# A change to a kernel

A Trainium2 kernel in raw Bass. Each change is traced through the code before it is run; then its result is given, and at the end why.

## The inputs

From the reference program:

~~~python
D_MODEL = 1024
BATCH = 1
SEQ = 512
DEPTH = 2
GRID_W = 64
CTX_LEN = 256
EPS = 1e-6
N_MOD = 6
POOL_GROUPS = 4
POOL_GDIM = D_MODEL // 16
POOL_DIM = POOL_GROUPS * POOL_GDIM
POOL_WINDOWS = (2, 4, 8, 16)
SSD_HEADS = 4
SSD_HEAD_DIM = 64
SSD_INNER = SSD_HEADS * SSD_HEAD_DIM
SSD_GROUPS = 2
SSD_STATE = 64
SSD_CONV = 5
SSD_CHUNK = 128
SSD_DIRS = 2
SSD_XBC = SSD_INNER + 2 * SSD_GROUPS * SSD_STATE
SSD_PROJ = SSD_INNER + SSD_XBC + SSD_DIRS * SSD_HEADS
ATTN_HEADS = 4
ATTN_KV_HEADS = 2
HEAD_DIM = 128
ATTN_REP = ATTN_HEADS // ATTN_KV_HEADS
ATTN_DIM = ATTN_HEADS * HEAD_DIM
KV_DIM = ATTN_KV_HEADS * HEAD_DIM
ATTN_PROJ = ATTN_DIM + 2 * KV_DIM
Q_BLOCK = 128
ROPE_THETA = 10000.0
D_MIX = POOL_DIM + SSD_INNER + ATTN_DIM
D_IN = POOL_DIM + SSD_PROJ + ATTN_PROJ
D_FF = -(-(8 * D_MODEL) // (3 * 256)) * 256
kernel_name = 'hybrid_pool_ssd_gqa_dit_block'
_drawn_inputs = setup_inputs
def setup_inputs(seed: int = 0) -> dict:
    key = jax.random.key(seed)
    ks = jax.random.split(key, 24)
    f32 = jnp.float32
    def nrm(k, shape, scale):
        return jax.random.normal(k, shape, f32) * scale
    dt0 = jnp.exp(jax.random.uniform(ks[13], (DEPTH, SSD_DIRS, SSD_HEADS), f32, math.log(1e-3), math.log(1e-1)))
    return {
        'x': nrm(ks[0], (BATCH, SEQ, D_MODEL), 1.0),
        'c': nrm(ks[1], (BATCH, D_MODEL), 1.0),
        'ctx': nrm(ks[2], (BATCH, CTX_LEN, D_MODEL), 1.0),
        'c_ctx': nrm(ks[3], (D_MODEL,), 1.0),
        'norm1_w': 1.0 + nrm(ks[4], (DEPTH, D_MODEL), 0.05),
        'norm2_w': 1.0 + nrm(ks[5], (DEPTH, D_MODEL), 0.05),
        'w_mod': nrm(ks[6], (DEPTH, D_MODEL, N_MOD * D_MODEL), 0.5 * D_MODEL ** -0.5),
        'b_mod': nrm(ks[7], (DEPTH, N_MOD * D_MODEL), 0.02),
        'w_in': nrm(ks[8], (DEPTH, D_MODEL, D_IN), D_MODEL ** -0.5),
        'pool_w': nrm(ks[9], (DEPTH, POOL_GROUPS, POOL_GDIM, POOL_GDIM), POOL_GDIM ** -0.5),
        'pool_scale': 1.0 + nrm(ks[10], (DEPTH, POOL_DIM), 0.1),
        'conv_w': nrm(ks[11], (DEPTH, SSD_CONV, SSD_XBC), SSD_CONV ** -0.5),
        'conv_b': nrm(ks[12], (DEPTH, SSD_XBC), 0.02),
        'dt_bias': dt0 + jnp.log(-jnp.expm1(-dt0)),
        'a_log': jnp.log(jax.random.uniform(ks[14], (DEPTH, SSD_DIRS, SSD_HEADS), f32, 1.0, 16.0)),
        'd_skip': 1.0 + nrm(ks[15], (DEPTH, SSD_DIRS, SSD_HEADS), 0.1),
        'ssd_norm_w': 1.0 + nrm(ks[16], (DEPTH, SSD_INNER), 0.05),
        'q_norm_w': 1.0 + nrm(ks[17], (DEPTH, HEAD_DIM), 0.05),
        'k_norm_w': 1.0 + nrm(ks[18], (DEPTH, HEAD_DIM), 0.05),
        'w_out': nrm(ks[19], (DEPTH, D_MIX, D_MODEL), D_MIX ** -0.5),
        'w1': nrm(ks[20], (DEPTH, D_MODEL, D_FF), D_MODEL ** -0.5),
        'w3': nrm(ks[21], (DEPTH, D_MODEL, D_FF), D_MODEL ** -0.5),
        'w2': nrm(ks[22], (DEPTH, D_FF, D_MODEL), D_FF ** -0.5),
    }
def setup_inputs(seed=0):
    import zlib
    import numpy as np
    out = dict(_drawn_inputs(seed))
    spreads = {}
    factors = {'ctx': 4.852,
     'norm1_w': 3.055,
     'pool_scale': 2.761,
     'conv_b': 8.0,
     'd_skip': 8.0,
     'ssd_norm_w': 5.096,
     'q_norm_w': 8.0,
     'k_norm_w': 8.0}
    for name, (base, spread) in spreads.items():
        noise = np.random.default_rng([zlib.crc32(name.encode()), seed]).standard_normal(out[name].shape)
        drawn = base * np.exp(spread * noise) if base else spread * noise
        out[name] = jnp.asarray(drawn.astype(out[name].dtype))
    for name, factor in factors.items():
        out[name] = (out[name] * factor).astype(out[name].dtype)
    return out
~~~

## The kernel

This version passes the check below. Parts that the changes do not touch are left out, as marked.

~~~python
from contextlib import ExitStack
import numpy as np
import concourse.bass as bass
from concourse import mybir
ALU = mybir.AluOpType
ACT = mybir.ActivationFunctionType
F32 = mybir.dt.float32
F32R = mybir.dt.float32r
AX_X = mybir.AxisListType.X
P = 128
D = 1024
KC = D // P
CTX, SEQ = 256, 512
T = CTX + SEQ
TT = T // P
# ... lines 16 to 21 left out
HEADS = 4
HD_SSD = 64
DIRS = 2
ATT_HEADS, KV_HEADS, HEAD_DIM = 4, 2, 128
D_FF = 2816
OFF_POOL, OFF_Z, OFF_XBC, OFF_TOK = 0, 256, 512, 1024
N_DT = DIRS * HEADS
# ... lines 29 to 47 left out
STEPS = TT - 1
INCS = dict(
    sq_ready=KC, acc_ready=KC - 2, acc_last=1, ss_ready=1, root_ready=1, rstd_ready=1, rstd_pe=1, rstd_out=1, t_ready=KC, h_hi_ready=KC,
    h_lo_ready=KC, xp_hi_ready=KC, xp_lo_ready=KC, xp_used=KC - 1, xbc_ready=5, pads_zero=10, count_used=2, pooled_ready=2, qksq_ready=3, qkss_ready=3,
    qkrt_ready=3, qkn_ready=3, rope_s_ready=6, qk_ready=3, dt_in=1, dt_exp=2, a_ready=1, cs_pe=1, cs_ready=3,
# ... lines 53 to 59 stand in the diff
    j = np.arange(P)
    ident = np.eye(P)
    le = (j[:, None] <= j[None, :]).astype(np.float64)
    ge = (j[:, None] >= j[None, :]).astype(np.float64)
# ... lines 64 to 85 left out
class OwnOrder:
    def __init__(self, sem):
        self.sem, self.n, self.i, self.per, self.base = sem, 0, None, 0, 0
# ... lines 89 to 93 left out
    def mark(self, ins):
        ins.then_inc(self.sem, 1)
        self.n += 1
        return self.n if self.i is None else self.i * self.per + self.n
def hybrid_kernel(nc, x, c, ctx, c_ctx, norm1_w, norm2_w, w_mod, b_mod, w_in, pool_w, pool_scale, conv_w,
                  conv_b, dt_bias, a_log, d_skip, ssd_norm_w, q_norm_w, k_norm_w, w_out, w1, w3, w2,
                  table, count, out):
    with ExitStack() as stack:
# ... lines 102 to 106 left out
        def put(name, shape, dt=F32, at=None):
            size = 4 * int(np.prod(shape[1:]))
            if at is None:
# ... lines 110 to 141 left out
        cs_tok = put("cs_tok", [P, DIRS, TT, HEADS])
# ... lines 143 to 200 left out
        e_in = put("e_in", [P, DIRS, HEADS, P], at=S0 + 9216)
        e_cum = put("e_cum", [P, HEADS, P], at=S0 + 13312)
        g_mask = put("g_mask", [P, DIRS, 2, P], at=S0 + 17408)
        x_dt = put("x_dt", [P, DIRS, 256], at=S0 + 19456)
# ... lines 205 to 207 left out
        h_prev = put("h_prev", [P, TT, 256], at=M0)
        c_both = put("c_both", [P, 2, T], at=M0 + 4 * TT * 256)
        banks = stack.enter_context(nc.psum_tensor("banks", [P, 8, 512], F32))
        flat = banks[:, :, :].rearrange("p b n -> p (b n)")
        def sem(name):
            return stack.enter_context(nc.semaphore(name))
# ... lines 214 to 270 left out
        p_ready = sem("p_ready")
        pv_pe, pv_out = sem("pv_pe"), sem("pv_out")
        g_pe, cb_pe = sem("g_pe"), sem("cb_pe")
        gm_ready = sem("gm_ready")
# ... lines 275 to 281 stand in the diff
        y_pe, y_out = sem("y_pe"), sem("y_out")
        gz_ready = sem("gz_ready")
        gsq_ready = sem("gsq_ready")
        gss_pe = sem("gss_pe")
# ... lines 286 to 309 left out
        for l in range(DEPTH):
            n = tile_base[l] + N_FEAT + N_TOK + N_OUT
            ub, db = [], []
            for f in FF_BLOCKS:
                ub.append(n)
                db.append(n + 2 * f)
                n += 2 * f + KC
            up_base.append(ub)
            down_base.append(db)
# ... lines 319 to 342 left out
        turn_of = {q: k for k, q in enumerate(ORDER)}
# ... lines 344 to 352 left out
        for k, slab in enumerate([(q, kc) for q in ORDER[:2] for kc in range(KC)] + [s for n in sorted(slabs_behind) for s in slabs_behind[n]]):
# ... lines 354 to 365 left out
        def mixer_events(l):
            fwd, bwd = list(range(TT)), [1, 0, 5, 4, 3, 2]
            chunks = list(range(TT)) if l < DEPTH - 1 else list(range(2, TT))
            states = [("state", k, ((fwd[k], fwd[k + 1]), (bwd[k], bwd[k + 1]))) for k in range(STEPS)]
            ev = [("tr", "x", 0), ("tr", "x", 1), ("tr", "b", 0), ("tr", "k", 0), ("tr", "k", 1), ("cs",), ("q23", 0),
                  ("pool", 0), ("pool", 1), ("q23", 1), ("tr", "q", 0)]
            ev += states[:1] + [("q23", 2)] + states[1:2] + [("q23", 3)]
            states = states[2:]
            units = []
            for h in range(ATT_HEADS):
                if l < DEPTH - 1:
                    units.append((h, -1))
                units += [(h, t) for t in range(SEQ // P)]
            gates = []
            for ft in range(2):
                gates += [("gz", ft), ("gs", ft)]
            gates += [("gr",)] + [("gi", r) for r in range(len(gate_rounds(l)))]
            early = [("mh", j) for j in range(INCS["m_early"])]
# ... lines 384 to 389 stand in the diff
                    ev.append(("S", u, units[u]))
                if 2 <= u < len(units) + 2:
                    ev.append(("trP", u - 2, units[u - 2]))
                if u < len(units):
                    ev.append(("exp", u, units[u]))
                if u >= 3:
                    ev.append(("PV", u - 3, units[u - 3]))
                gate_now = not todo and last_c is None
# ... lines 398 to 404 stand in the diff
                    ev.append(("ssd", last_c))
# ... lines 406 to 414 stand in the diff
            assert not todo and last_c is None and not states and not gates and not early
            return ev, units, two_buffers
        def gate_rounds(l):
            cols = [(ft, t) for ft in range(2) for t in range(lat0(l) // P, TT)]
# ... lines 419 to 421 left out
        def score_bank(u, two_buffers):
            return 4 if u >= two_buffers and (u - two_buffers) % 2 == 0 else 0
        block = stack.enter_context(nc.Block())
        @block.sync
        def _(sp):
            def vector_rows(l):
                for dst, n, src in (
# ... lines 429 to 432 left out
                ):
                    sp.dma_start(vrows[l][dst:dst + n, :], src).then_inc(vrows_landed[l], 16)
# ... lines 435 to 447 left out
            def load_tile(slot, need_lo, src, n_k, width):
                if need_lo is not None:
                    sp.wait_ge(lo_ready, need_lo)
                dst = raw[slot][:, 0:n_k * width].rearrange("p (k n) -> p k n", k=n_k)
                sp.dma_start(dst, src).then_inc(raw_landed[slot], 16)
            def cols(w, l, col, width=P, k0=0, n_k=KC):
                return w[l].rearrange("(k p) n -> p k n", p=P)[:, k0:k0 + n_k, bass.ds(col, width)]
            def small_parameters():
                def bcast(dst, src):
                    sp.dma_start(dst, src.partition_broadcast(P)).then_inc(small_landed, 16)
# ... lines 458 to 474 left out
            for l in range(DEPTH):
# ... lines 476 to 487 left out
                for n in range(N_TOK):
# ... lines 489 to 491 left out
                    dst = raw[N % 4][:, 0:4 * width].rearrange("p (k n) -> p k n", k=4)
                    if st == 0:
                        sp.dma_start(dst[:, :, 256:264], cols(w_in, l, OFF_TOK, N_DT, 4 * half, 4)).then_inc(dt_landed[half], 16)
                    sp.dma_start(dst[:, :, 0:256], cols(w_in, l, TOK_COLS[st], 256, 4 * half, 4)).then_inc(raw_landed[N % 4], 16)
# ... lines 496 to 500 left out
                for g in range(2):
                    for d in range(DIRS):
                        sp.dma_start(c_both[64 * d:64 * d + 64, g, lat0(l):T], c_T[64 * g:64 * g + 64, g, lat0(l):T]).then_inc(c_both_landed, 16)
                for n in range(N_OUT):
                    N = base + N_FEAT + N_TOK + n
                    load_tile(n % 4, N - 3, cols(w_out, l, n * P), KC, P)
                f0 = 0
                if l == 0:
                    sp.wait_ge(y_pe, INCS["y_pe"])
# ... lines 510 to 537 left out
        def _(pool):
# ... lines 539 to 557 left out
            for l in range(DEPTH):
# ... lines 559 to 575 left out
                for ft in range(2):
# ... lines 577 to 588 left out
                    link(pool.tensor_tensor(win_a[0:64, w0:w1_], win_a[0:64, w0:w1_], inv_n[0:64, w0:w1_], ALU.mult))
                    pool.tensor_tensor(win_a[64:P, w0:w1_], win_b[64:P, w0:w1_], inv_n[64:P, w0:w1_], ALU.mult).then_inc(count_used, 1)
# ... lines 591 to 593 left out
                def rotary_sine(seq):
# ... lines 595 to 603 left out
                    for half in range(2):
                        pool.tensor_tensor(tv[:, :, half, :], xv[:, :, 1 - half, :], sv[:, :, half, :], ALU.mult)\
# ... lines 606 to 608 left out
                ev, units, two_buffers = mixer_events(l)
                n_st = n_y = 0
                for e in ev:
                    if e == ("q23", 2):
                        rotary_sine(2)
                    elif e[0] == "state":
# ... lines 615 to 620 left out
                        for d in range(DIRS):
                            cc = e[2][d][0]
                            ins = pool.tensor_tensor(x_w[:, n_st % 2, d, :].rearrange("p (h q) -> p h q", h=HEADS),
                                                     x_tok[:, cc, :].rearrange("p (h q) -> p h q", h=HEADS),
                                                     w_state[:, d, cc, :].unsqueeze(2).to_broadcast([P, HEADS, HD_SSD]), ALU.mult)
                        ins.then_inc(xw_ready, 1)
                        if n_st == 1:
# ... lines 628 to 631 left out
                            for d in range(DIRS):
                                pool.memset(h_prev[64 * d:64 * d + 64, d, :], 0.0).then_inc(pads_zero, 1)
                            pool.wait_ge(pads_zero, l * INCS["pads_zero"] + 10)
                        n_st += 1
                    elif e[0] == "ssd":
                        cc = e[1]
                        if n_y:
                            pool.wait_ge(y_pe, l * INCS["y_pe"] + n_y)
                        else:
                            pool.wait_ge(st_pe, l * INCS["st_pe"] + STEPS)
                            pool.wait_ge(c_both_landed, 64 * (l + 1))
                        for d in range(DIRS):
                            pool.tensor_tensor(x_dt[:, d, :].rearrange("p (h q) -> p h q", h=HEADS),
                                               x_tok[:, cc, :].rearrange("p (h q) -> p h q", h=HEADS),
# ... lines 646 to 659 stand in the diff
        def _(act):
            own = OwnOrder(s_act)
            def link(ins):
# ... lines 663 to 694 left out
            def mean_root(n, r0):
                act.wait_ge(ss_ready, n * INCS["ss_ready"] + 1)
                act.activation(rstd[:, r0 // P:TT], banks[:, 5, r0 // P:TT] if n else rstd[:, 0:TT], ACT.Sqrt, bias=eps[:, 0:1], scale=1.0 / D).then_inc(root_ready, 1)
            def scaled_hi(n, j, sp_):
                for a, b in sp_:
                    ins = act.activation(h_hi[:, j, a:b], x_res[:, j, a:b], ACT.Copy,
                                         scale=gain[n // 2][:, n % 2, 0 if a == CTX else 1, j:j + 1])
# ... lines 702 to 705 left out
            def first_gate(l, sp_):
                act.wait_ge(pair_free[0], pair_use(up_base[l][0]) + 1)
                for a, b in sp_:
                    g = 0 if a == CTX else 1
                    ins = act.activation(silu_a[:, a:b], silu_a[:, a:b], ACT.Silu, bias=shift_out[:, 0, g:g + 1])
                ins.then_inc(first_silu, 1)
            def norm(l, which, sp_, first):
                n = 2 * l + which
                r0 = sp_[0][0]
                def chunk(j):
                    act.wait_ge(t_ready, n * INCS["t_ready"] + j + 1)
                    for a, b in sp_:
                        g = 0 if a == CTX else 1
                        m = own.mark(act.activation(nrm[:, j % 2, a:b], nrm[:, j % 2, a:b], ACT.Identity,
                                                    bias=mods[l][:, 3 * which, g, j:j + 1], scale=gain[l][:, which, g, j:j + 1]))
# ... lines 721 to 765 left out
            for l in range(DEPTH):
# ... lines 767 to 783 left out
                for n in range(N_FEAT):
                    N = base + n
# ... lines 786 to 789 left out
                    if n == 4 and l == 0:
                        vectors(1)
                        act.wait_ge(small_landed, 16 * 9 * DEPTH)
                        for k in range(DEPTH):
                            act.activation(neg_a[k][:, :], neg_a[k][:, :], ACT.Exp).then_inc(small_act, 1)
# ... lines 795 to 802 left out
                def head_root(seq):
                    h0 = 2 * tok_from(l, 2) if seq else 0
                    act.wait_ge(qkss_ready, l * INCS["qkss_ready"] + seq + 1)
                    act.activation(qk_rt[:, seq, h0:12], qk_ss[:, seq, h0:12], ACT.Sqrt, bias=eps[:, 0:1],
                                   scale=1.0 / HEAD_DIM).then_inc(qkrt_ready, 1)
                for n in range(N_TOK):
                    N = base + N_FEAT + n
# ... lines 810 to 818 left out
                    for t in range(t0, TT):
# ... lines 820 to 825 left out
                        dst = v_tok[:, t, :] if st == 1 else qk[:, (2, None, 0, 1)[st], t, :]
                        act.activation(dst, banks[:, t, 0:256], ACT.Copy).then_inc(tok_free, 1)
# ... lines 828 to 836 left out
                    if st == 1:
                        act.wait_ge(dt_in, l * INCS["dt_in"] + 1)
                        act.activation(dt_n[:, :, :], dt_n[:, :, :], ACT.Exp).then_inc(dt_exp, 1)
                        act.wait_ge(dt_exp, l * INCS["dt_exp"] + 1)
                        act.activation(dt_n[:, :, :], dt_n[:, :, :], ACT.Ln, bias=ones[:, 0:1]).then_inc(dt_exp, 1)
                ev, units, two_buffers = mixer_events(l)
# ... lines 843 to 850 left out
                for e in ev:
                    if e == ("q23", 0):
                        head_root(2)
                    elif e[0] == "tr":
# ... lines 855 to 862 left out
                        else:
                            act.activation(q_T[:, e[2] % 2, CTX:T], src, ACT.Copy, scale=float(HEAD_DIM) ** -0.5).then_inc(trA_out, 1)
                        nA += 1
                    elif e[0] == "cs":
                        act.wait_ge(cs_pe, l * INCS["cs_pe"] + 1)
                        act.activation(decay[:, :, :, :].rearrange("p d c h -> p (d c h)"), banks[:, 7, 48:96], ACT.Exp).then_inc(cs_ready, 1)
                        act.activation(decay_all[:, :, :].rearrange("p c h -> p (c h)"), banks[:, 7, 96:144], ACT.Exp).then_inc(cs_ready, 1)
                        act.activation(cs_tok[:, :, :, :].rearrange("p d c h -> p (d c h)"), banks[:, 7, 0:48], ACT.Copy).then_inc(cs_ready, 1)
                    elif e[0] == "pool":
                        act.wait_ge(pm_pe, l * INCS["pm_pe"] + 2)
                        act.activation(mix[:, e[1], r0:T], bank_of(2 + e[1], r0, T, False),
                                       ACT.Copy, scale=vecs[l][:, V_PS + e[1]:V_PS + e[1] + 1]).then_inc(pm_out, 1)
                    elif e[0] == "exp":
# ... lines 876 to 879 left out
                        sb = score_bank(u, two_buffers)
                        if t < 0:
                            act.activation(probs[:, u % 3, 0:256], banks[:, sb, 0:256], ACT.Exp, bias=neg_max[:, u % 2, 0:1],
                                           accum_out=p_sum[:, u % 2, 0:1])
                            act.activation(probs[:, u % 3, 256:512], banks[:, sb, 256:512], ACT.Exp, bias=neg_max[:, u % 2, 1:2],
                                           accum_out=p_sum[:, u % 2, 1:2]).then_inc(exp_ready, 1)
                        else:
                            act.activation(probs[:, u % 3, :], flat[:, 512 * sb:512 * sb + T], ACT.Exp, bias=neg_max[:, u % 2, 0:1],
# ... lines 888 to 907 left out
                    elif e[0] == "ssd":
                        cc = e[1]
                        if n_y:
                            act.wait_ge(y_pe, l * INCS["y_pe"] + n_y)
# ... lines 912 to 926 stand in the diff
                        if e[1]:
                            act.wait_ge(gss_pe, l * INCS["gss_pe"] + 1)
                        act.activation(gn_sq[:, r0:T], mix[:, 2 + e[1], r0:T], ACT.Square).then_inc(gsq_ready, 1)
                    elif e[0] == "gr":
                        act.wait_ge(gss_pe, l * INCS["gss_pe"] + 2)
                        act.activation(gn_r[:, :, r0 // P:TT], banks[:, 6, 0:2 * TT].rearrange("p (f t) -> p f t", f=2)[:, :, r0 // P:TT],
                                       ACT.Sqrt, bias=eps[:, 0:1], scale=1.0 / P).then_inc(groot_ready, 1)
# ... lines 934 to 952 left out
                for b, nf in enumerate(FF_BLOCKS):
# ... lines 954 to 996 left out
                    for n in range(KC):
                        N = down_base[l][b] + n
# ... lines 999 to 1017 left out
        def _(dve):
# ... lines 1019 to 1026 left out
            def mod_bias(l, part):
                dve.wait_ge(rows_T, turn_of[l * N_MOD + part] + 1)
                for t in range(2):
                    rows = banks[:, 6, P * t:P * t + P].rearrange("p (g r) -> p r g", g=4)[:, 0:2, :]
                    v0 = V_BMOD + KC * part + t
                    bias = vecs[l][:, v0:v0 + 7:2].unsqueeze(1).to_broadcast([P, 2, 4])
                    dve.tensor_tensor(mods[l][:, part, :, t:KC:2], rows, bias, ALU.add).then_inc(mods_ready, 1)
# ... lines 1034 to 1053 left out
            def make_gain(l, which):
                dve.wait_ge(mods_ready, 2 * (turn_of[l * N_MOD + 1 + 3 * which] + 1))
                v0 = (V_N1, V_N2)[which]
                dve.scalar_tensor_tensor(gain[l][:, which, :, :], mods[l][:, 1 + 3 * which, :, :], 1.0,
                                         vecs[l][:, v0:v0 + KC].unsqueeze(1).to_broadcast([P, 2, KC]),
                                         ALU.add, ALU.mult).then_inc(gain_ready, 1)
# ... lines 1060 to 1093 left out
            def norm(l, which, sp_, first):
# ... lines 1095 to 1100 left out
                def times(j):
                    if j >= 2:
                        dve.wait_ge(h_lo_ready, n * KC + j - 1)
                    dve.tensor_tensor(nrm[:, j % 2, r0:T], x_res[:, j, r0:T], rstd_all[:, r0:T], ALU.mult).then_inc(t_ready, 1)
# ... lines 1105 to 1158 left out
            for l in range(DEPTH):
# ... lines 1160 to 1163 left out
                def conv(k):
                    N = base + XBC0 + k
# ... lines 1166 to 1188 left out
                for n in range(N_FEAT):
# ... lines 1190 to 1195 left out
                    if n == 6 and l == 0:
                        dve.wait_ge(small_act, DEPTH)
                        for k in range(DEPTH):
                            dve.tensor_scalar(neg_a[k][:, :], neg_a[k][:, :], -1.0, None, ALU.mult).then_inc(small_ready, 1)
                            for half in range(2):
                                rows = slice(64 * half, 64 * half + 64)
                                dve.tensor_tensor(skip[k][rows, :], skip2[k][rows, half:HEADS:2],
                                                  skip2[k][rows, HEADS + half:2 * HEADS:2], ALU.add).then_inc(small_ready, 1)
                def first_head(seq):
                    return 2 * tok_from(l, 2) if seq else 0
                def reduce_heads(seq):
                    h0 = first_head(seq)
                    dve.wait_ge(qksq_ready, l * INCS["qksq_ready"] + seq + 1)
                    dve.tensor_reduce(qk_ss[:, seq, h0:12], qk_sq[:, h0:12, :], AX_X, ALU.add).then_inc(qkss_ready, 1)
                def scale_heads(seq):
                    h0 = first_head(seq)
# ... lines 1212 to 1223 left out
                for n in range(N_TOK):
# ... lines 1225 to 1235 left out
                    if n == 5:
                        dve.wait_ge(dt_exp, l * INCS["dt_exp"] + 2)
                        link(dve.tensor_tensor(dts[:, :, :], dt_m[:, :, :], dt_n[:, :, :], ALU.add))
                        dve.tensor_tensor(a_tok[:, :, :], dts[:, :, :], neg_a[l][:, :].unsqueeze(1).to_broadcast([P, TT, N_DT]),
                                          ALU.mult).then_inc(a_ready, 1)
# ... lines 1241 to 1248 left out
                ev, units, two_buffers = mixer_events(l)
                nA = nB = n_st = n_y = n_pv = 0
                scaled = -1
# ... lines 1252 to 1254 left out
                def scale_probs(u, t):
                    dve.wait_ge(exp_ready, l * INCS["exp_ready"] + u + 1)
                    if t < 0:
                        link(dve.reciprocal(p_inv[:, u % 2, 0:2], p_sum[:, u % 2, 0:2]))
                        for q in range(2):
                            v = probs[:, u % 3, 256 * q:256 * q + 256]
                            ins = dve.tensor_scalar(v, v, p_inv[:, u % 2, q:q + 1], None, ALU.mult)
                        ins.then_inc(p_ready, 1)
                    else:
                        link(dve.reciprocal(p_inv[:, u % 2, 0:1], p_sum[:, u % 2, 0:1]))
                        v = probs[:, u % 3, :]
                        dve.tensor_scalar(v, v, p_inv[:, u % 2, 0:1], None, ALU.mult).then_inc(p_ready, 1)
                def y_evac(cc, k):
                    dve.wait_ge(y_pe, l * INCS["y_pe"] + k + 1)
                    if k == 0:
                        dve.wait_ge(qk_ready, l * INCS["qk_ready"] + 3)
                    for ft in range(2):
                        dve.scalar_tensor_tensor(mix[:, 2 + ft, cc * P:(cc + 1) * P], x_T[:, ft, cc * P:(cc + 1) * P],
                                                 skip[l][:, ft:ft + 1], banks[:, 6, ft * P:(ft + 1) * P],
                                                 ALU.mult, ALU.add).then_inc(y_out, 1)
                for e in ev:
# ... lines 1276 to 1280 left out
                    elif e[0] == "tr":
                        if e[1] != "q" or l < DEPTH - 1:
# ... lines 1283 to 1290 left out
                            else:
                                ins = dve.tensor_scalar(q_T[:, e[2] % 2, 0:CTX], src, float(HEAD_DIM) ** -0.5, None, ALU.mult)
# ... lines 1293 to 1295 left out
                    elif e[0] == "cs":
                        dve.wait_ge(cs_ready, l * INCS["cs_ready"] + 1)
                        dve.tensor_tensor(w_state[:, :, :, :], decay[:, :, :, :],
                                          dts[:, :, :].rearrange("p c (d h) -> p d c h", d=DIRS), ALU.mult).then_inc(ws_ready, 1)
                        dve.wait_ge(cs_ready, l * INCS["cs_ready"] + 3)
                    elif e[0] == "state":
# ... lines 1302 to 1305 left out
                        halves_of = [(slice(64 * d, 64 * d + 64), d, cc, nxt) for d, (cc, nxt) in enumerate(e[2])]
                        if n_st:
                            dve.wait_ge(st_ready, l * INCS["st_ready"] + n_st)
                            for rows, d, cc, nxt in halves_of:
                                m = own.mark(dve.tensor_tensor(
                                    h_prev[rows, nxt, :].rearrange("p (h q) -> p h q", h=HEADS),
                                    h_prev[rows, cc, :].rearrange("p (h q) -> p h q", h=HEADS),
                                    decay_all[rows, cc, 4 * d:4 * d + 4].unsqueeze(2).to_broadcast([64, HEADS, HD_SSD]), ALU.mult))
                            dve.wait_ge(s_dve, m)
                        dve.wait_ge(st_pe, l * INCS["st_pe"] + n_st + 1)
                        for rows, d, cc, nxt in halves_of:
                            if n_st:
                                ins = dve.tensor_tensor(h_prev[rows, nxt, :], h_prev[rows, nxt, :], banks[rows, 4 + n_st % 2, 0:256], ALU.add)
                            else:
                                ins = dve.tensor_copy(h_prev[rows, nxt, :], banks[rows, 4, 0:256])
                        ins.then_inc(st_ready, 1)
# ... lines 1322 to 1328 stand in the diff
                        sb = score_bank(u, two_buffers)
                        if t < 0:
                            dve.tensor_reduce(neg_max[:, u % 2, 0:2], banks[:, sb, :].rearrange("p (q n) -> p q n", q=2), AX_X,
                                              ALU.max, negate=True).then_inc(max_ready, 1)
                        else:
                            dve.tensor_reduce(neg_max[:, u % 2, 0:1], flat[:, 512 * sb:512 * sb + T], AX_X, ALU.max, negate=True).then_inc(max_ready, 1)
                    elif e[0] == "trP":
                        u, (h, t) = e[1], e[2]
                        if scaled < u:
                            scale_probs(u, t)
                            scaled = u
# ... lines 1340 to 1346 left out
                    elif e[0] == "ssd":
                        cc = e[1]
                        dve.wait_ge(ecum_ready, l * INCS["ecum_ready"] + 2 * n_y + 1)
                        for h in range(HEADS):
                            ins = dve.tensor_scalar(e_in[:, 0, h, :], banks[:, 5, h * P:(h + 1) * P], cs_tok[:, 0, cc, h:h + 1],
                                                    0.0, ALU.subtract, ALU.min)
                        ins.then_inc(d_ready, 1)
                        dve.wait_ge(g_pe, l * INCS["g_pe"] + n_y + 1)
                        for d, tri in ((0, tri_le), (1, tri_ge)):
# ... lines 1356 to 1367 stand in the diff
                        v = mix[:, 2 + e[1], r0:T]
                        dve.tensor_tensor(v, v, silu_z[:, e[1], r0:T], ALU.mult).then_inc(gz_ready, 1)
                    elif e[0] == "gr":
                        dve.wait_ge(groot_ready, l * INCS["groot_ready"] + 1)
                        dve.reciprocal(gn_r[:, :, r0 // P:TT], gn_r[:, :, r0 // P:TT]).then_inc(ginv_ready, 1)
                    elif e[0] == "gi":
                        cols = gate_rounds(l)[e[1]]
                        dve.wait_ge(gsp_pe, sum(len(gate_rounds(k)) for k in range(l)) + e[1] + 1)
                        for ft in sorted({f for f, _ in cols}):
                            ts = [k for k, (f, _) in enumerate(cols) if f == ft]
                            a = P * cols[ts[0]][1]
                            v = mix[:, 2 + ft, a:a + P * len(ts)]
                            dve.scalar_tensor_tensor(v, v, vecs[l][:, V_SN + ft:V_SN + ft + 1],
                                                     banks[:, 6, P * ts[0]:P * (ts[-1] + 1)], ALU.mult, ALU.mult).then_inc(gn_done, 1)
# ... lines 1382 to 1385 left out
                for n in range(N_OUT):
                    N = base + N_FEAT + N_TOK + n
# ... lines 1388 to 1397 left out
                for b, nf in enumerate(FF_BLOCKS):
                    nb = up_base[l][b]
                    gb = l * sum(FF_BLOCKS) + sum(FF_BLOCKS[:b])
                    def up(i, first=False):
# ... lines 1402 to 1409 left out
                        for j in range(4):
# ... lines 1411 to 1417 left out
                            if j % 2 and not (first and j == 1):
# ... lines 1419 to 1421 left out
                                dve.tensor_tensor(g_f[:, f, r0:T], silu_a[:, r0:T], bank_of(1, r0, T, l < DEPTH - 1), ALU.mult)\
# ... lines 1423 to 1434 left out
                    for n in range(KC):
                        N = down_base[l][b] + n
# ... lines 1437 to 1449 left out
        def _(pe):
# ... lines 1451 to 1574 left out
            for l in range(DEPTH):
# ... lines 1576 to 1615 left out
                ev, units, two_buffers = mixer_events(l)
# ... lines 1617 to 1620 left out
                def transposes(jobs):
# ... lines 1622 to 1628 left out
                    for k, src in enumerate(jobs):
# ... lines 1630 to 1636 left out
                for e in ev:
# ... lines 1638 to 1665 left out
                    elif e[0] == "state":
# ... lines 1667 to 1670 left out
                        for g in range(2):
                            for d in range(DIRS):
# ... lines 1673 to 1676 left out
                    elif e[0] == "S":
                        u, (h, t) = e[1], e[2]
                        pe.wait_ge(trA_out, l * INCS["trA_out"] + max(q_job[h][0], k_job[0]))
                        pe.wait_ge(trB_out, l * INCS["trB_out"] + max(q_job[h][1], k_job[1]))
                        sb = score_bank(u, two_buffers)
                        if u == two_buffers:
                            pe.wait_ge(d_ready, l * INCS["d_ready"] + n_y)
                            pe.wait_ge(d_back_ready, l * INCS["d_back_ready"] + n_y)
                        elif u:
                            pe.wait_ge(exp_ready, l * INCS["exp_ready"] + (u if u < two_buffers else u - 1))
                        k_h = k_T[:, h // 2, :]
                        if t < 0:
                            for q in range(2):
                                ins = pe.matmul(banks[:, sb, 256 * q:256 * q + 256], q_T[:, h % 2, q * P:(q + 1) * P], k_h[:, 0:CTX],
                                                start=True, stop=True)
# ... lines 1692 to 1702 left out
                    elif e[0] == "PV":
# ... lines 1704 to 1709 left out
                        for k in range(2 if t < 0 else TT):
                            if t < 0:
                                dst, rhs = banks[:, 7, 0:CTX], p_T[:, u % 2, 2 * k:2 * k + 2, :].rearrange("p q n -> p (q n)")
                            else:
                                dst, rhs = banks[:, 7, t * P:(t + 1) * P], p_T[:, u % 2, k, :]
                            ins = pe.matmul(dst, v_tok[:, k, g * P:(g + 1) * P], rhs, start=(k == 0), stop=(k == (1 if t < 0 else TT - 1)))
                        ins.then_inc(pv_pe, 1)
                        n_pv += t < 0 or t == SEQ // P - 1
                    elif e[0] == "ssd":
                        cc = e[1]
                        if n_y == 0:
                            pe.wait_ge(pads_zero, l * INCS["pads_zero"] + 10)
                            pe.wait_ge(st_ready, l * INCS["st_ready"] + n_st)
                        for d in range(DIRS):
                            if n_y:
                                pe.wait_ge((d_ready, d_back_ready)[d], l * INCS["d_ready"] + n_y)
                            for h in range(HEADS):
                                ins = pe.matmul(banks[:, 5 - d, h * P:(h + 1) * P], a_tok[:, cc, 4 * d + h:4 * d + h + 1].to_broadcast([P, P]),
                                                (tri_le, tri_ge)[d], start=True, stop=True)
                            ins.then_inc(cb_pe, 1)
                        if n_y:
                            pe.wait_ge(y_out, l * INCS["y_out"] + 2 * n_y)
                        pe.matmul(banks[:, 6, 256:512].rearrange("p (g s) -> p g s", g=2), b_T[:, cc * P:(cc + 1) * P],
                                  c_T[:, :, cc * P:(cc + 1) * P], start=True, stop=True).then_inc(g_pe, 1)
# ... lines 1734 to 1748 stand in the diff
                        if e[1] == 0:
                            pe.wait_ge(y_out, l * INCS["y_out"] + 2 * n_y)
                        for t in range(lat0(l) // P, TT):
                            ins = pe.matmul(banks[:, 6, TT * e[1] + t:TT * e[1] + t + 1], gn_sq[:, t * P:(t + 1) * P], ones[:, 0:1],
                                            start=True, stop=True)
                        ins.then_inc(gss_pe, 1)
                    elif e[0] == "gi":
# ... lines 1756 to 1760 left out
                        for k, (ft, t) in enumerate(gate_rounds(l)[e[1]]):
                            ins = pe.matmul(banks[:, 6, P * k:P * (k + 1)], gn_r[:, ft, t:t + 1].to_broadcast([P, P]), ident, start=True, stop=True)
# ... lines 1763 to 1767 left out
                for b, nf in enumerate(FF_BLOCKS):
# ... lines 1769 to 1821 left out
def kernel(**inputs):
# ... lines 1823 to 1829 left out
    for name, a in [(n, inputs[n]) for n in _INS] + [("table", table), ("count", count)]:
        a = _np.ascontiguousarray(a)
        arrays[f"in_{name}_dram"] = a
        args.append(nc.dram_tensor(f"in_{name}_dram", a.shape, _mybir.dt.from_np(a.dtype), kind="ExternalInput").ap())
    for i, (shape, dtype) in enumerate(_OUTS):
        dt = _mybir.dt.from_np(_np.dtype(dtype))
        args.append(nc.dram_tensor(f"out_{i}_dram", shape, dt, kind="ExternalOutput").ap())
# ... lines 1837 to 1840 left out
~~~

## The check

Each version is built for the chip and then run in the instruction-level simulator with its race detector on. The run must end, and the outputs must be finite and agree with the reference within bounds. A version can fail by a data race, a semaphore race, a deadlock, NaN or inf, wrong values, a read of memory that it has not written, or a refusal by the build. The simulator fills memory that was never written with NaN and refuses most reads of bytes that still belong to an earlier tile.

## Change 1, to the kernel above

~~~diff
--- before.py
+++ after.py
@@ -53,7 +53,7 @@
     ws_ready=1, trA=TR_A, trA_out=TR_A, trB=TR_B, trB_out=TR_B, xw_ready=STEPS, st_pe=STEPS, st_ready=STEPS,
     pm_pe=2, pm_out=2, s_ready=UNITS, max_ready=UNITS, exp_ready=UNITS, p_ready=UNITS, pv_pe=UNITS,
     pv_out=2 * ATT_HEADS, g_pe=TT, cb_pe=2 * TT, gm_ready=2 * TT, d_ready=TT, d_back_ready=TT, ecum_ready=2 * TT,
-    e_ready=2 * TT, w_ready=TT, w_back_ready=TT, cdec_ready=TT, xdt_ready=2 * TT, y_pe=TT, y_out=2 * TT, gz_ready=2,
+    e_ready=2 * TT, w_ready=2 * TT, cdec_ready=2 * TT, xdt_ready=2 * TT, y_pe=TT, y_out=2 * TT, gz_ready=2,
     gsq_ready=2, gss_pe=2, groot_ready=1, ginv_ready=1, m_early=2, m_hi_ready=KC, m_lo_ready=KC,
 )
 def shape_constants():
@@ -275,7 +275,7 @@
         d_ready, d_back_ready = sem("d_ready"), sem("d_back_ready")
         ecum_ready = sem("ecum_ready")
         e_ready = sem("e_ready")
-        w_ready, w_back_ready = sem("w_ready"), sem("w_back_ready")
+        w_ready = sem("w_ready")
         cdec_ready = sem("cdec_ready")
         c_both_landed = sem("c_both_landed")
         xdt_ready = sem("xdt_ready")
@@ -384,6 +384,8 @@
             todo = list(chunks)
             last_c, two_buffers = None, None
             for u in range(len(units) + 3):
+                if last_c is not None:
+                    ev.append(("ssd_w", last_c, u))
                 if u < len(units):
                     if two_buffers is None and not states and not todo:
                         two_buffers = u
@@ -398,7 +400,7 @@
                 if last_c is not None:
                     ev.append(("ssd_y", last_c))
                     last_c = None
-                if gate_now and gates and gates[0][0] != "gi":
+                if gate_now and gates and gates[0][0] in ("gs", "gi"):
                     ev.append(gates.pop(0))
                 if todo and not states:
                     last_c = todo.pop(0)
@@ -406,9 +408,9 @@
                 for _ in range(2):
                     if states:
                         ev.append(states.pop(0))
-                if gate_now and gates:
+                if gate_now and gates and gates[0][0] in ("gz", "gr"):
                     ev.append(gates.pop(0))
-                elif gate_now and early and (early[0][1] < 4 or u >= 3 and units[min(u, len(units) + 2) - 3][0] > early[0][1] - 4):
+                elif gate_now and not gates and early and (early[0][1] < 4 or u >= 3 and units[min(u, len(units) + 2) - 3][0] > early[0][1] - 4):
                     ev.append(early.pop(0))
                 if u < len(units) and units[u][1] == 1 and units[u][0] + 1 < ATT_HEADS:
                     ev.append(("tr", "q", units[u][0] + 1))
@@ -646,14 +648,10 @@
                                                dts[:, cc, 4 * d:4 * d + 4].unsqueeze(2).to_broadcast([P, HEADS, HD_SSD]), ALU.mult)\
                                 .then_inc(xdt_ready, 1)
                         pool.wait_ge(ecum_ready, l * INCS["ecum_ready"] + 2 * n_y + 2)
-                        v = e_cum[:, :, :].rearrange("p (g r) s -> p g r s", r=2)
-                        pool.tensor_tensor(v, v, c_both[:, :, cc * P:(cc + 1) * P].unsqueeze(2).to_broadcast([P, 2, 2, P]), ALU.mult)\
-                            .then_inc(cdec_ready, 1)
-                        pool.wait_ge(e_ready, l * INCS["e_ready"] + 2 * n_y + 2)
-                        pool.wait_ge(gm_ready, l * INCS["gm_ready"] + 2 * n_y + 2)
-                        v = e_in[:, 1, :, :].rearrange("p (g r) s -> p g r s", r=2)
-                        pool.tensor_tensor(v, v, g_mask[:, 1, :, :].unsqueeze(2).to_broadcast([P, 2, 2, P]), ALU.mult)\
-                            .then_inc(w_back_ready, 1)
+                        for g in range(2):
+                            v = e_cum[:, 2 * g:2 * g + 2, :]
+                            pool.tensor_tensor(v, v, c_both[:, g, cc * P:(cc + 1) * P].unsqueeze(1).to_broadcast([P, 2, P]), ALU.mult)\
+                                .then_inc(cdec_ready, 1)
                         n_y += 1
                 sum_squares(2 * l + 1, r0)
         @block.scalar
@@ -912,15 +910,16 @@
                         for d in range(DIRS):
                             act.wait_ge(cb_pe, l * INCS["cb_pe"] + 2 * n_y + d + 1)
                             rows = slice(64 * d, 64 * d + 64)
+                            if d == 1:
+                                for h in range(HEADS):
+                                    ins = act.activation(e_in[:, 1, h, :], banks[:, 4, h * P:(h + 1) * P], ACT.Relu,
+                                                         bias=cs_tok[:, 1, cc, h:h + 1], scale=-1.0)
+                                ins.then_inc(d_back_ready, 1)
+                                act.wait_ge(d_ready, l * INCS["d_ready"] + n_y + 1)
+                                act.activation(e_in[:, 0, :, :], e_in[:, 0, :, :], ACT.Exp).then_inc(e_ready, 1)
+                                act.wait_ge(d_back_ready, l * INCS["d_back_ready"] + n_y + 1)
+                                act.activation(e_in[:, 1, :, :], e_in[:, 1, :, :], ACT.Exp, scale=-1.0).then_inc(e_ready, 1)
                             act.activation(e_cum[rows, :, :].rearrange("p h s -> p (h s)"), banks[rows, 5 - d, :], ACT.Exp).then_inc(ecum_ready, 1)
-                        for h in range(HEADS):
-                            ins = act.activation(e_in[:, 1, h, :], banks[:, 4, h * P:(h + 1) * P], ACT.Relu,
-                                                 bias=cs_tok[:, 1, cc, h:h + 1], scale=-1.0)
-                        ins.then_inc(d_back_ready, 1)
-                        act.wait_ge(d_ready, l * INCS["d_ready"] + n_y + 1)
-                        act.activation(e_in[:, 0, :, :], e_in[:, 0, :, :], ACT.Exp).then_inc(e_ready, 1)
-                        act.wait_ge(d_back_ready, l * INCS["d_back_ready"] + n_y + 1)
-                        act.activation(e_in[:, 1, :, :], e_in[:, 1, :, :], ACT.Exp, scale=-1.0).then_inc(e_ready, 1)
                         n_y += 1
                     elif e[0] == "gz":
                         act.wait_ge(gz_ready, l * INCS["gz_ready"] + e[1] + 1)
@@ -1322,7 +1321,7 @@
                         n_st += 1
                     elif e[0] == "S":
                         u, (h, t) = e[1], e[2]
-                        if u:
+                        if scaled < u - 1:
                             scale_probs(u - 1, units[u - 1][1])
                             scaled = u - 1
                         dve.wait_ge(s_ready, l * INCS["s_ready"] + u + 1)
@@ -1356,12 +1355,18 @@
                             dve.tensor_tensor(g_mask[:, d, :, :], banks[:, 6, 256:512].rearrange("p (g s) -> p g s", g=2),
                                               tri.unsqueeze(1).to_broadcast([P, 2, P]), ALU.mult).then_inc(gm_ready, 1)
                         n_y += 1
+                    elif e[0] == "ssd_w":
+                        u = e[2]
+                        if scaled < u - 1:
+                            scale_probs(u - 1, units[u - 1][1])
+                            scaled = u - 1
+                        dve.wait_ge(gm_ready, l * INCS["gm_ready"] + 2 * n_y)
+                        for d in range(DIRS):
+                            dve.wait_ge(e_ready, l * INCS["e_ready"] + 2 * n_y - 1 + d)
+                            v = e_in[:, d, :, :].rearrange("p (g r) s -> p g r s", r=2)
+                            dve.tensor_tensor(v, v, g_mask[:, d, :, :].unsqueeze(2).to_broadcast([P, 2, 2, P]), ALU.mult)\
+                                .then_inc(w_ready, 1)
                     elif e[0] == "ssd_y":
-                        dve.wait_ge(e_ready, l * INCS["e_ready"] + 2 * n_y - 1)
-                        dve.wait_ge(gm_ready, l * INCS["gm_ready"] + 2 * n_y)
-                        v = e_in[:, 0, :, :].rearrange("p (g r) s -> p g r s", r=2)
-                        dve.tensor_tensor(v, v, g_mask[:, 0, :, :].unsqueeze(2).to_broadcast([P, 2, 2, P]), ALU.mult)\
-                            .then_inc(w_ready, 1)
                         y_evac(e[1], n_y - 1)
                     elif e[0] == "gz":
                         dve.wait_ge(y_out, l * INCS["y_out"] + 2 * n_y)
@@ -1734,15 +1739,20 @@
                         n_y += 1
                     elif e[0] == "ssd_y":
                         cc = e[1]
-                        pe.wait_ge(w_ready, l * INCS["w_ready"] + n_y)
-                        pe.wait_ge(w_back_ready, l * INCS["w_back_ready"] + n_y)
-                        pe.wait_ge(cdec_ready, l * INCS["cdec_ready"] + n_y)
-                        for h in range(HEADS):
-                            dst = banks[64 * (h % 2):64 * (h % 2) + 64, 6, (h // 2) * P:(h // 2 + 1) * P]
-                            terms = [(x_dt[:, d, 64 * h:64 * h + 64], e_in[:, d, h, :]) for d in range(DIRS)]
-                            terms.append((h_prev[:, cc, 64 * h:64 * h + 64], e_cum[:, h, :]))
-                            for k, (lhs, rhs) in enumerate(terms):
-                                ins = pe.matmul(dst, lhs, rhs, start=(k == 0), stop=(k == len(terms) - 1))
+                        pe.wait_ge(xdt_ready, l * INCS["xdt_ready"] + 2 * n_y)
+                        for h0 in (0, 2):
+                            for k in range(DIRS + 1):
+                                if k == DIRS:
+                                    pe.wait_ge(cdec_ready, l * INCS["cdec_ready"] + 2 * n_y - 1 + h0 // 2)
+                                elif h0 == 0:
+                                    pe.wait_ge(w_ready, l * INCS["w_ready"] + 2 * n_y - 1 + k)
+                                for h in (h0, h0 + 1):
+                                    dst = banks[64 * (h % 2):64 * (h % 2) + 64, 6, (h // 2) * P:(h // 2 + 1) * P]
+                                    if k < DIRS:
+                                        lhs, rhs = x_dt[:, k, 64 * h:64 * h + 64], e_in[:, k, h, :]
+                                    else:
+                                        lhs, rhs = h_prev[:, cc, 64 * h:64 * h + 64], e_cum[:, h, :]
+                                    ins = pe.matmul(dst, lhs, rhs, start=(k == 0), stop=(k == DIRS))
                         ins.then_inc(y_pe, 1)
                     elif e[0] == "gs":
                         pe.wait_ge(gsq_ready, l * INCS["gsq_ready"] + e[1] + 1)
~~~

### Trace

1. The hunks, in order.
 - INCS: `w_ready` and `cdec_ready` go from TT to 2*TT; `w_back_ready` goes, along with its semaphore.
 - mixer_events: `("ssd_w", last_c, u)` is added at the head of a trip. `gs`/`gi` keep the slot before the new chunk, `gz`/`gr` the later one, and `early` waits for empty `gates`.
 - Pool: the `e_cum` product is split by g into two increments, and the backward `e_in` product leaves.
 - ScalarE: the Relus from bank 4 (`d_back_ready`) and both `e_in` Exps move ahead of the d=1 `e_cum` Exp, which also reads bank 4.
 - VectorE: the `S` guard becomes `scaled < u - 1`; `ssd_w` does both `e_in` products; `ssd_y` keeps only `y_evac`.
 - TensorE: `ssd_y` gains an `xdt_ready` wait and a reordered matmul nest into bank 6.

2. Schedule by hand. Two of the five states are emitted early and three remain. Trip u=0 pops two and u=1 pops one. The `if todo and not states` test comes before those pops, so the first chunk starts at u=2. For l=0 the six chunks start at u=2..7, each with its `ssd_w` and `ssd_y` on the next trip. At u=8 `todo` and `states` are empty, so `two_buffers = 8`. The order there is `ssd_w`, S(8), later `ssd_y`. For l=1 four chunks start at u=2..5 and `two_buffers = 6`.

3. Do the gates still drain? For l=0, `gate_now` is first true at u=9: gz0 at 9, gs0 and gz1 at 10, gs1 and gr at 11. The `gi` rounds follow one per trip, then two `early` events one per trip, both below 4. The loop runs 23 trips, and 19 for l=1, starting from u=7. The cutting lines of `gate_rounds` are left out, but 12 columns at 128 columns each in a 512-wide bank give about three rounds. There is room for the assert.

4. Semaphore counts. VectorE's `n_y` is already raised when `ssd_w` runs. For the first chunk it waits `gm_ready` 2 and `e_ready` 1, then 2, and raises `w_ready` to 1 and 2. TensorE waits `2 * n_y - 1 + k`, so 1 and 2. `cdec_ready` is waited at 1 for heads 0, 1 and at 2 for heads 2, 3, matching Pool's g=0, 1. For chunk six they are 11 and 12. In l=1 the base is 12 and l=0 really made 12. `xdt_ready` 2*n_y matches two per chunk. These agree.

5. Does the new matmul nest lose partial sums? Heads h0 and h0+1 write partitions 0-63 and 64-127 of bank 6, interleaved. The Trainium skill's PSUM page says a `first_mm` clears bits for the whole bank but only in the quadrants written. Head 0's start touches quadrants 0-1 and head 1's touches 2-3. Heads 2 and 3 start only after heads 0 and 1 have finished, and only bits are cleared, so the finished data stays. VectorE reads G in columns 256:512 of that bank before its `w_ready` increments: `ssd_w` waits on `gm_ready` 2*n_y first. This closes.

6. Can VectorE deadlock? `ssd_w` at u scales probability u-1, which needs `exp_ready` u; ScalarE emits exp(u-1) in the previous trip, before `ssd`. ScalarE's moved wait on `d_ready` needs VectorE's subtraction, which waits only for `ecum_ready` 2*n_y+1, the d=0 Exp. That Exp still comes first. At u=0 the new guard is -1 < -1, false, as before. No cycle shows.

7. `e_in` and `e_cum` reuse. ScalarE and Pool wait on `y_pe` before the next chunk, and VectorE's `y_evac` does too. TensorE raises `y_pe` after the last matmul reading `e_in`, `e_cum` and `x_dt`. Pool's two products cover disjoint head pairs, after `ecum_ready` 2*n_y+2. The operands are SBUF only, legal for Pool. This closes.

8. The bank 4 reads. Bank 4 is read in a chunk by the four Relus and by `act.activation(e_cum[rows, :, :]..., banks[rows, 5 - d, :], ACT.Exp)` with d=1: partitions 64-127 of bank 4. Before the change that Exp preceded the Relus on ScalarE, so `d_back_ready` stood behind it on a strict FIFO queue. Now `d_back_ready` rises after the Relus, two large Exps follow, each behind a wait, and only then comes the read of bank 4. Who relies on `d_back_ready` as meaning that bank 4 is free?

9. First user: the next chunk's matmuls, `pe.wait_ge((d_ready, d_back_ready)[d], ...)` before writing `banks[:, 5 - d, ...]`. On TensorE the previous `ssd_y` stands ahead and waits `cdec_ready` 2*n_y, which Pool raises only after `ecum_ready` 2*n_y+2. So the d=1 Exp has finished. This user is closed by the cdec wait.

10. Second user: S at `u == two_buffers`. Its waits are `trA_out`, `trB_out`, `d_ready` and `d_back_ready` at n_y. For l=0, u=8 is unit (1, 2), and `score_bank` gives 4. The matmuls write `flat[:, 2048:2816]`-sized scores, which is all of bank 4 and half of bank 5, as the reader `flat[:, 512 * sb:512 * sb + T]` shows. TensorE's n_y is 6. `ssd_y` of chunk six, with its cdec wait, comes after S(8) in the event list, so the closing of step 9 does not apply. `ssd_w` gives TensorE no instruction in the printed lines.

11. Does another wait cover it? `d_ready` 6 depends only on the d=0 Exp, covering bank 5. `trA_out` and `trB_out` are asked for q_job[1] and k_job[0], jobs ahead of chunk six's `ssd`. At u=7, unit (1, 1), `("tr", "q", 2)` also lands after the `ssd`, but S(8) uses head 1, so its output is not awaited. Its transpose-side waits are left out; no printed line ties them to `ecum_ready`. `exp_ready` is not waited in this branch.

12. So TensorE may begin S(8) once four Relus and VectorE's subtraction are done, while ScalarE still has Exps of `e_in[:, 0]` and `e_in[:, 1]` to run before reading bank 4 in partitions 64-127. The score write and the Exp read of the same bytes have no ordering. The skill's PSUM page also names such a TensorE write against a ScalarE read in one bank and quadrant as a collision. In l=1 the same happens at S(6), after chunk four.

13. Ranking. Counts, gate order, accumulation and reuse of the SBUF buffers close. The unordered pair on bank 4 at `two_buffers` arises in both layers, from static program order. If the score write lands first, e_cum would also be wrong, but the race detector meets the unordered accesses first. The forecast is a data race between TensorE's score matmul and ScalarE's d=1 e_cum Exp.

Verdict before the run: it fails with a data race (chance of passing: 5 in 100).

### Result

The version failed with a data race.

~~~text
PsumBankConflict: PSUM bank conflict (core 0): PE WRITE(banks) and the earlier Activation READ(banks) both use PSUM bank 4, partitions 64-95, and nothing orders them: the earlier instruction is Activation instruction #227 and engine PE is only synchronized with Activation instructions through #224.
Prior Instruction I-1582 : ACT Activation out=[dt.float32@e_cum_144_set+32768:[[512, 64], [1, 512]]] in=[dt.float32@banks_set+264192:[[4096, 64], [1, 512]], 0, 1, 0] func=ActivationFunctionType.Exp  update:S[ecum_ready]++1
Current Instruction I-6916 :  PE Matmult wait:S[d_back_ready]>=6 out=[dt.float32@banks_set+2048:[[4096, 128], [1, 512]]] in=[dt.float32@k_T_140_set:[[1536, 128], [1, 512]], dt.float32@q_T_141_set+1280:[[1536, 128], [1, 128]]] start_tensor_calc=True stop_tensor_calc=True tile_size=(128, 128) tile_position=(0, 0) 
~~~

## Trying a fix

Step 12 found this fault. PE's write at banks_set+2048, held by `d_back_ready` 6, is S(8); Activation #227 is chunk six's d=1 `e_cum` Exp, three after Relu #224. S needs a wait for `ecum_ready` 2*n_y, which keeps the new ScalarE order.

~~~diff
--- before.py
+++ after.py
@@ -1688,4 +1688,5 @@
                             pe.wait_ge(d_ready, l * INCS["d_ready"] + n_y)
                             pe.wait_ge(d_back_ready, l * INCS["d_back_ready"] + n_y)
+                            pe.wait_ge(ecum_ready, l * INCS["ecum_ready"] + 2 * n_y)
                         elif u:
                             pe.wait_ge(exp_ready, l * INCS["exp_ready"] + (u if u < two_buffers else u - 1))
~~~

The wait asks for 12 in layer 0 and 12 + 8 in layer 1, and the last of these increments is the Exp that reads bank 4. ScalarE issues it in the trip before S, behind VectorE's subtraction, which needs nothing from S, so no cycle forms. Later increments come only with the next layer. A second fault hidden behind this one, in the moved gate events or their left-out lines, is the main risk. Chance of passing: 88 in 100.

The patched version passed the check.

The run confirms that nothing else in the change fails the check; it was not run on a chip. The added wait cures the fault: TensorE may write bank 4 only after the read has completed. It orders S behind that read and so behind the work ahead of the read on ScalarE. The overlap given up is that of S at `two_buffers` with the `e_in` Exps ahead of the read. `d_ready` and `d_back_ready` there are now implied, since ScalarE waits for both before the d=1 `e_cum` Exp.

## Why change 1 failed

The rule comes from the message: two engines that use one PSUM bank on the same partitions need an order between them. A count raised by a compute instruction proves that instruction, the compute ahead of it on that engine and what these waited for, not a read issued later.

Before the change the d=1 Exp stood before the Relus, so `d_back_ready` covered it on ScalarE's strict FIFO. The Trainium skill's PSUM page makes it harm on a chip: a TensorE write overlapping a ScalarE read in one bank and quadrant raises `PSUM_COLLISION` with wrong data.

The trace in hindsight. Step 1 is wrong that `gi` keeps the slot before the new chunk: the old guard `gates[0][0] != "gi"` shut it out, so `gi` moves there. Step 11 leaves out `k_job[1]`, which the `trB_out` wait takes; both `k` transposes stand ahead of the trips, so its conclusion holds. Steps 8 to 12 decided it, and they hold: step 8 asked who relies on `d_back_ready`, step 9 closed the next chunk's matmuls, and steps 10 and 11 showed that S(8) has no such cover. The result settles step 11's doubt over left-out transpose waits, since none of them ordered the two accesses. Step 3's "about three rounds" rested on left-out lines; the patched version passes, so the gates drain. The l=1 case, S(6), was not reached in the failing version.

To carry over. When a read of a PSUM bank is moved behind a semaphore increment on its engine, list every wait on that semaphore and check whether each later use of the bank by another engine has another wait that covers the moved read, because one consumer may be covered by a neighbouring wait while another is not.
